# A change to a kernel

A Trainium2 kernel in raw Bass for eight cores. Each change is traced through the code before it is run; then its result is given, and at the end why.

## The inputs

From the reference program:

~~~python
D_MODEL = 1024
BATCH = 8
SEQ = 2048
DEPTH = 1
GDN_HEADS = 8
GDN_HEAD_DIM = 128
GDN_WIDTH = GDN_HEADS * GDN_HEAD_DIM
GDN_CONV = 4
CHUNK = 64
CONV_WIDTH = 1024
SHORT_CONV = 3
MIX_WIDTH = GDN_WIDTH + CONV_WIDTH
EPS = 1e-6
PROJ_SPLITS = (
    3 * GDN_WIDTH,
    GDN_WIDTH,
    GDN_HEADS,
    GDN_HEADS,
    CONV_WIDTH,
    CONV_WIDTH,
    CONV_WIDTH,
    CONV_WIDTH,
)
PROJ_WIDTH = sum(PROJ_SPLITS)
def setup_inputs(seed: int = 0) -> dict:
    key = jax.random.key(seed)
    ks = jax.random.split(key, 12)
    f32 = jnp.float32
    x = jax.random.normal(ks[0], (BATCH, SEQ, D_MODEL), f32)
    norm_in_w = 1.0 + 0.02 * jax.random.normal(ks[1], (DEPTH, D_MODEL), f32)
    w_in = jax.random.normal(ks[2], (DEPTH, D_MODEL, PROJ_WIDTH), f32) * D_MODEL ** -0.5
    conv_qkv_w = jax.random.normal(ks[3], (DEPTH, GDN_CONV, 3 * GDN_WIDTH), f32) * GDN_CONV ** -0.5
    A_log = jnp.log(jax.random.uniform(ks[4], (DEPTH, GDN_HEADS), f32, minval=1.0, maxval=16.0))
    dt = jnp.exp(jax.random.uniform(ks[5], (DEPTH, GDN_HEADS), f32,
                                    minval=math.log(1e-3), maxval=math.log(1e-1)))
    dt_bias = dt + jnp.log(-jnp.expm1(-dt))
    gdn_norm_w = 1.0 + 0.02 * jax.random.normal(ks[6], (DEPTH, GDN_HEAD_DIM), f32)
    conv_w = jax.random.normal(ks[7], (DEPTH, SHORT_CONV, CONV_WIDTH), f32) * SHORT_CONV ** -0.5
    conv_b = 0.01 * jax.random.normal(ks[8], (DEPTH, CONV_WIDTH), f32)
    w_out = jax.random.normal(ks[9], (DEPTH, MIX_WIDTH, D_MODEL), f32) * MIX_WIDTH ** -0.5
    final_norm_w = 1.0 + 0.02 * jax.random.normal(ks[10], (D_MODEL,), f32)
    return {"x": x, "norm_in_w": norm_in_w, "w_in": w_in, "conv_qkv_w": conv_qkv_w,
            "A_log": A_log, "dt_bias": dt_bias, "gdn_norm_w": gdn_norm_w,
            "conv_w": conv_w, "conv_b": conv_b, "w_out": w_out,
            "final_norm_w": final_norm_w}
~~~

## The kernel

This version passes the check below. Parts that the changes do not touch are left out, as marked.

~~~python
import numpy as np
from contextlib import ExitStack
import concourse.bass as bass
import concourse.mybir as mybir
from concourse.bass_utils import run_bass_kernel_spmd
F32 = mybir.dt.float32
BF16 = mybir.dt.bfloat16
F32R = mybir.dt.float32r
AF = mybir.ActivationFunctionType
ALU = mybir.AluOpType
L = 2048
D = 1024
NT = 16
EPS = 1e-6
NEG = -30000.0
NH = 8
NU = NH * 4
NXT = 6
T = 20.0
PROJ = {"k": 0.0, "q": 3.2, "v": 10.8}
CONV = {"k": 6.4, "q": 8.6, "v": 17.6}
Z_AT = 14.0
TURN_K, GRAM, QQ_AT, TURN_V = 11.0, 12.0, 17.2, 26.5
WINDOW = 25.0
SOLVE, BACK, SPREAD = 21.5, 33.0, 41.0
INV = {"Q": 44.6, "QT": 45.2, "Q2": 47.6, "QU": 48.2, "Q2T": 50.2, "Q2W": 52.4, "Q4T": 53.0, "Q4W": 55.8}
SCAN, TILE = 56.0, 5.0
OUT_AT, TURN_O = 87.4, 90.0
T_CONV = NU * T + 100.0
T_OUT = T_CONV + 128 * 2.0 + 10.0
def play(*streams):
    live = []
    for s in streams:
        at = next(s, None)
        if at is not None:
            live.append([at, len(live), s])
    while live:
        first = min(live, key=lambda e: (e[0], e[1]))
        at = next(first[2], None)
        if at is None:
            live.remove(first)
        else:
            first[0] = at
# ... lines 44 to 75 left out
BANKS = bank_table()
def chain_use(k, j, i):
    u = 12 * k + 3 * j + i
    return 5 + u % 2, u // 2
class Count:
    def __init__(self, sem):
        self.sem = sem
        self.n = 0
    def up(self, instruction):
        self.n += 1
        instruction.then_inc(self.sem, 1)
        return self.n
    def wait(self, engine):
        engine.wait_ge(self.sem, self.n)
def build_nc():
    nc = bass.Bass("TRN2", target_bir_lowering=False)
    def din(name, shape):
        return nc.dram_tensor(name, list(shape), F32, kind="ExternalInput").ap()
# ... lines 94 to 111 left out
    y_d = nc.dram_tensor("y", [L, D], F32, kind="ExternalOutput").ap()
    scr_g = nc.dram_tensor("scr_g", [NU, 512], F32, kind="Internal").ap()
    scr_x = nc.dram_tensor("scr_x", [2, 128, 512], F32, kind="Internal").ap()
    scr_uv = nc.dram_tensor("scr_uv", [2, 32, 512], F32, kind="Internal").ap()
# ... lines 116 to 118 left out
    def sb(name, shape, dt=F32):
        return es.enter_context(nc.sbuf_tensor("s_" + name, list(shape), dt))
    def sbe(name, shape, dt=F32):
        return esE.enter_context(nc.sbuf_tensor("s_" + name, list(shape), dt))
    def sbg(name, shape, dt=F32):
        return esG.enter_context(nc.sbuf_tensor("s_" + name, list(shape), dt))
    def sem(name):
        return es.enter_context(nc.semaphore(name))
# ... lines 127 to 130 left out
    identb = sb("identb", [128, 128], BF16)
    ltri = sb("ltri", [128, 128])
    ones = sb("ones", [128, 128])
    mneg = sb("mneg", [128, 128])
    offm = sb("offm", [128, 128])
    diagm = sb("diagm", [128, 128])
    id16 = sb("id16", [32, 16, 16])
# ... lines 138 to 147 left out
    PB = [es.enter_context(nc.psum_tensor(f"p_pb{i}", [128, 512], F32)) for i in range(8)]
# ... lines 149 to 160 left out
    AQ = sbg("AQ", [128, 4, 4, 128], F32R)
    Xoff = sbg("Xoff", [128, 2, 4, 128], F32R)
    Q1, Q1T, Q2, Q2T, Q4T = (sbg(n, [128, 4, 128], F32R) for n in ("Q1", "Q1T", "Q2", "Q2T", "Q4T"))
# ... lines 164 to 167 left out
    gc = sbg("gc", [128, 8, NT])
# ... lines 169 to 174 left out
    Grow = [sbg(f"Grow{i}", [128, 512]) for i in range(2)]
    td = sbg("td", [128, 512])
# ... lines 177 to 182 left out
    pk = sbg("pk", [128, NT])
    sk = sbg("sk", [128, NT])
    eq = sbg("eq", [128, NT])
    so = sbg("so", [128, NT])
    mo = sbg("mo", [128, NT])
    ro = sbg("ro", [128, NT])
    junk2 = sbg("junk2", [128, 4, 128])
    junk4 = sbg("junk4", [128, 4, 128])
    Xf = sbg("Xf", [128, 4, 128], F32R)
    Xb = sbg("Xb", [32, 16, 16])
    Uw = sbg("Uw", [32, 16, 16])
    tw = sbg("tw", [32, 16, 16])
    UVb = sbg("UVb", [32, 16, 2, 16])
    UVc = sbg("UVc", [128, 4, 2, 16])
    UV = sbg("UV", [128, 2, 4, 128], F32R)
    W = [sbg(f"W{i}", [128, 4, 128], F32R) for i in range(2)]
    Ks = [sbg(f"Ks{i}", [128, 4, 128], F32R) for i in range(4)]
    zt = [sbg(f"zt{i}", [128, 128], F32R) for i in range(2)]
    yv = [sbg(f"yv{i}", [128, 128], F32R) for i in range(2)]
    Sst = [sbg(f"S{i}", [128, 128], F32R) for i in range(2)]
    Ob = [sbg(f"Ob{i}", [128, 4, 128]) for i in range(2)]
    ob = [sbg(f"ob{i}", [128, 4, 128], BF16) for i in range(2)]
    esG.close()
    mixC = sb("mixC", [128, 8, L], BF16)
    Csb = [sb(f"Csb{i}", [128, 512]) for i in range(2)]
    xp3 = sb("xp3", [128, 514])
    acc3 = [sb(f"acc3{i}", [128, 512]) for i in range(2)]
    szc = [sb(f"szc{i}", [128, 512]) for i in range(2)]
    Bsb = [sb(f"Bsb{i}", [128, 512]) for i in range(2)]
    wo = sb("wo", [128, 16, D], BF16)
    fnwb = sb("fnwb", [128, D])
# ... lines 214 to 216 left out
    yt = [sb(f"yt{i}", [128, D]) for i in range(3)]
    st3 = sb("st3", [128, NT, 4])
    id_in, nw_in, c_sp, c_pool = sem("id_in"), sem("nw_in"), sem("c_sp"), sem("c_pool")
    x_in = [sem(f"x_in{i}") for i in range(NXT)]
    w_in = [sem(f"w_in{i}") for i in range(2)]
    wo_in = [sem(f"wo_in{i}") for i in range(4)]
    fn_in = sem("fn_in")
    xr_in = [sem(f"xr_in{i}") for i in range(3)]
    y_out = [sem(f"y_out{i}") for i in range(3)]
    g_out, x_out, xb_in, uv_out, uv_in = (sem(n) for n in ("g_out", "x_out", "xb_in", "uv_out", "uv_in"))
    gr_in = [sem(f"gr_in{i}") for i in range(2)]
    idb_ok, idr_ok, ones_ok, ea_ok = (sem(n) for n in ("idb_ok", "idr_ok", "ones_ok", "ea_ok"))
    sq1_ok, ms1_ok, rs1_ok, hb_ok, hp_full, hTa_ok, hTd_ok = (
        sem(n) for n in ("sq1_ok", "ms1_ok", "rs1_ok", "hb_ok", "hp_full", "hTa_ok", "hTd_ok"))
    bg_mm, bg_ok, beta_ok, dt_ok, sp_ok, g3_ok, gc_mm, gc_ok, gt_mm, gt_ok, ec_all, nec_ok, dl_ok, ed_all = (
        sem(n) for n in ("bg_mm", "bg_ok", "beta_ok", "dt_ok", "sp_ok", "g3_ok", "gc_mm", "gc_ok", "gt_mm", "gt_ok",
                         "ec_all", "nec_ok", "dl_ok", "ed_all"))
    full = [sem(f"b{i}_full") for i in range(8)]
    read = [sem(f"b{i}_read") for i in range(8)]
    tail_ok, dg_ok = sem("tail_ok"), sem("dg_ok")
    td_ok, dm_ok, ec_ok, qc_ok, nk_ok, pk_ok, sk_ok, xoff_ok, uvb_ok, uv_ok, s0_ok, osq_ok, mo_ok, ro_ok, ob_ok = (
        sem(n) for n in ("td_ok", "dm_ok", "ec_ok", "qc_ok", "nk_ok", "pk_ok", "sk_ok", "xoff_ok", "uvb_ok", "uv_ok", "s0_ok",
                         "osq_ok", "mo_ok", "ro_ok", "ob_ok"))
    xp30_ok, acc3_ok, mixc_ok, sq3_ok, ms3_ok, rs3_ok, y_ok = (
        sem(n) for n in ("xp30_ok", "acc3_ok", "mixc_ok", "sq3_ok", "ms3_ok", "rs3_ok", "y_ok"))
    own_act, own_dve, own_pool = sem("own_act"), sem("own_dve"), sem("own_pool")
    N_SP = 16 * 11
    N_POOL = 16
    def blk(tb):
        return slice(tb * 512, (tb + 1) * 512)
    def tok(t):
        return slice(t * 128, (t + 1) * 128)
    def bank(key):
        return PB[BANKS[key][0]]
    def wait_full(h, key):
        b, i = BANKS[key]
        h.wait_ge(full[b], i + 1)
    def wait_read(h, key):
        b, i = BANKS[key]
        h.wait_ge(read[b], i + 1)
    def wait_free(h, key):
        b, i = BANKS[key]
        if i:
            h.wait_ge(read[b], i)
    def filled(key, instruction):
        instruction.then_inc(full[BANKS[key][0]], 1)
    def taken(key, instruction):
        instruction.then_inc(read[BANKS[key][0]], 1)
    def wait_chain_full(h, k, j, i):
        b, c = chain_use(k, j, i)
        h.wait_ge(full[b], c + 1)
    def wait_chain_read(h, k, j, i):
        b, c = chain_use(k, j, i)
        h.wait_ge(read[b], c + 1)
    def wait_chain_free(h, k, j, i):
        b, c = chain_use(k, j, i)
        if c:
            h.wait_ge(read[b], c)
    def wait_state(h, k, j):
        if k % 4 == 0 and j == 0:
            h.wait_ge(s0_ok, k // 4 + 1)
        elif j:
            wait_chain_read(h, k, j - 1, 2)
        else:
            wait_chain_read(h, k - 1, 3, 2)
    with nc.Block() as block:
        @block.sync
        def _(sp):
            sp.dma_start(out=ident[:], in_=ident_d).then_inc(id_in, 16)
            for t in range(NXT):
                sp.dma_start(out=xt[t][:], in_=x_d[tok(t), :]).then_inc(x_in[t], 16)
                if t == 0:
                    sp.dma_start(out=nwb[:], in_=nw_d.partition_broadcast(128)).then_inc(nw_in, 16)
            for out, in_ in ((ltri[:], ltri_d), (mneg[:], mneg_d), (offm[:], offm_d), (diagm[:], diagm_d),
                             (id16[:].rearrange("p a b -> p (a b)"), id16_d), (gnw[:], gnw_d), (cqw[:], cqw_d), (cw[:], cw_d),
                             (cb[:], cb_d), (alog[:], alog_d.partition_broadcast(128)),
                             (dtb[:], dtb_d.partition_broadcast(128))):
                sp.dma_start(out=out, in_=in_).then_inc(c_sp, 16)
            for t in range(NXT, NT):
                sp.wait_ge(hb_ok, t - NXT + 1)
                sp.dma_start(out=xt[t % NXT][:], in_=x_d[tok(t), :]).then_inc(x_in[t % NXT], 16)
            sp.wait_ge(gt_ok, 1)
            sp.dma_start(out=scr_g.rearrange("n (t k) -> (n t) k", t=4), in_=gT[:]).then_inc(g_out, 16)
            sp.wait_ge(g_out, 16)
            def decay_rows(n):
                if n >= 2:
                    yield T * (n - 2) + WINDOW + 1.0
                    sp.wait_ge(ec_ok, n - 1)
                else:
                    yield T * (n - 3)
                sp.dma_start(out=Grow[n % 2][:], in_=scr_g[n:n + 1, :].partition_broadcast(128)).then_inc(gr_in[n % 2], 16)
            def blocks(n):
                s = n % 2
                yield T * n + 16.8
                wait_read(sp, ("G0", n))
                wait_read(sp, ("G1", n))
                sp.dma_start(out=scr_x[s], in_=Xf[:].rearrange("p t n -> p (t n)").bitcast(F32)).then_inc(x_out, 16)
                yield T * n + 18.8
                sp.wait_ge(x_out, 16 * (n + 1))
                for t in range(4):
                    diag = bass.AP(scr_x.tensor, s * 65536 + t * 128, [[16 * 512 + 16, 8], [512, 16], [1, 16]])
                    sp.dma_start(out=Xb[t * 8:(t + 1) * 8], in_=diag).then_inc(xb_in, 16)
                yield T * n + BACK + 0.1
                sp.wait_ge(uvb_ok, n + 1)
                sp.dma_start(out=scr_uv[s], in_=UVb[:].rearrange("p a u b -> p (a u b)")).then_inc(uv_out, 16)
                yield T * n + BACK + 2.2
                sp.wait_ge(uv_out, 16 * (n + 1))
                if n:
                    sp.wait_ge(uv_ok, 2 * n)
                rows = bass.AP(scr_uv.tensor, s * 16384, [[32, 128], [4096, 4], [1, 32]])
                sp.dma_start(out=UVc[:].rearrange("p t u b -> p t (u b)"), in_=rows).then_inc(uv_in, 16)
            play(*[f(n) for n in range(NU) for f in (decay_rows, blocks)])
            wait_read(sp, ("TU", NU - 1))
            sp.dma_start(out=fnwb[:], in_=fnw_d.partition_broadcast(128)).then_inc(fn_in, 16)
            for t in range(2):
                sp.dma_start(out=xr[t][:], in_=x_d[tok(t), :]).then_inc(xr_in[t], 16)
            for t in range(NT):
                if t + 2 < NT:
                    if t + 2 >= 3:
                        wait_read(sp, ("o0", t - 1))
                        wait_read(sp, ("o1", t - 1))
                    sp.dma_start(out=xr[(t + 2) % 3][:], in_=x_d[tok(t + 2), :]).then_inc(xr_in[(t + 2) % 3], 16)
                sp.wait_ge(y_ok, t + 1)
                sp.dma_start(out=y_d[tok(t), :], in_=yt[t % 3][:]).then_inc(y_out[t % 3], 16)
            for i in range(3):
                sp.wait_ge(y_out[i], 16 * len(range(i, NT, 3)))
        @block.gpsimd
        def _(pool):
# ... lines 345 to 347 left out
            def load_w(n):
                if 2 <= n <= NH + 1:
                    wait_full(pool, ("Z", 4 * (n - 2) + 3))
                elif n > NH + 1:
                    wait_full(pool, ("c3", 4 * (n - 2 - NH) + 3))
                pool.dma_start(out=wbuf[n % 2][:], in_=wsg_d[n].rearrange("(c p) n -> p c n", p=128)).then_inc(
                    w_in[n % 2], 16)
            def taps(hd, s):
                g = "qkv".index(s) * 8 + hd
                for j in range(4):
                    i = pool.tensor_scalar(out=dg[s][:, j, :], in0=ident[:], scalar1=cqw[:, j * 24 + g:j * 24 + g + 1],
                                           scalar2=1.0, op0=ALU.mult, op1=ALU.mult)
                i.then_inc(dg_ok, 1)
            def heads(n):
                for s in "kqv":
                    yield T * n + CONV[s] + 2.4
                    wait_full(pool, ("C" + s, n))
                    if n % 4 == 3:
                        pool.memset(xp[s][:, 0:3].bitcast(F32), 0.0).then_inc(tail_ok, 1)
                        if n + 1 < NU:
                            taps(n // 4 + 1, s)
                    else:
                        pool.tensor_copy(out=xp[s][:, 0:3], in_=xp[s][:, 512:515].bitcast(F32)).then_inc(tail_ok, 1)
            def weights(n):
                yield T * n + 18.5
                if n % 4 == 3:
                    load_w(n // 4 + 2)
            def decay_matrix(n):
                hd, tg = divmod(n, 4)
                yield T * (n - 1) + 11.4
                pool.wait_ge(gr_in[n % 2], 16 * (n // 2 + 1))
                if n:
                    pool.wait_ge(dm_ok, n)
                else:
                    pool.wait_ge(gc_ok, 2)
                    pool.wait_ge(c_sp, N_SP)
                own.up(pool.tensor_tensor(out=td[:].rearrange("p (t n) -> p t n", t=4),
                                          in0=Grow[n % 2][:].rearrange("p (t n) -> p t n", t=4),
                                          in1=gc[:, hd, 4 * tg:4 * tg + 4].unsqueeze(2).to_broadcast([128, 4, 128]),
                                          op=ALU.subtract))
                yield T * (n - 1) + 11.5
                own.wait(pool)
                pool.tensor_tensor(out=td[:].rearrange("p (t n) -> p t n", t=4), in0=td[:].rearrange("p (t n) -> p t n", t=4),
                                   in1=mneg[:].unsqueeze(1).to_broadcast([128, 4, 128]), op=ALU.add).then_inc(td_ok, 1)
            def gram(n):
                if n % 4 == 0:
                    yield T * n + SCAN - 0.9
                    if n:
                        wait_chain_read(pool, n - 1, 3, 2)
                    pool.memset(Sst[0][:].bitcast(F32), 0.0).then_inc(s0_ok, 1)
            def parts(n):
                yield T * n + 16.7
                wait_read(pool, ("G0", n))
                wait_read(pool, ("G1", n))
                if n >= 2:
                    wait_full(pool, ("QT", n - 2))
                pool.tensor_tensor(out=Xoff[:, n % 2, :, :], in0=Xf[:].bitcast(F32),
                                   in1=offm[:].unsqueeze(1).to_broadcast([128, 4, 128]), op=ALU.mult).then_inc(xoff_ok, 1)
                yield T * n + SOLVE
                if n:
                    pool.wait_ge(uv_out, 16 * n)
                own.up(pool.tensor_copy(out=Uw[:], in_=id16[:]))
                pool.wait_ge(xb_in, 64 * (n + 1))
                for i in range(15, 0, -1):
                    yield T * n + SOLVE + 0.75 * (16 - i)
                    own.wait(pool)
                    own.up(pool.tensor_tensor(out=tw[:, 0:i, i:16], in0=Xb[:, 0:i, i:i + 1].to_broadcast([32, i, 16 - i]),
                                              in1=Uw[:, i:i + 1, i:16].to_broadcast([32, i, 16 - i]), op=ALU.mult))
                    own.wait(pool)
                    own.up(pool.tensor_tensor(out=Uw[:, 0:i, i:16], in0=Uw[:, 0:i, i:16], in1=tw[:, 0:i, i:16],
                                              op=ALU.subtract))
                yield T * n + BACK
                own.wait(pool)
                pool.tensor_copy(out=UVb[:, :, 0, :], in_=Uw[:])
                pool.tensor_copy(out=UVb[:, :, 1, :], in_=Uw[:].rearrange("p a b -> p b a")).then_inc(uvb_ok, 1)
            def decayed(n):
                yield T * n + WINDOW + 2.5
                pool.wait_ge(ec_ok, n + 1)
                wait_read(pool, ("Cq", n))
                if n >= 3:
                    pool.wait_ge(full[7], n - 2)
                pool.tensor_tensor(out=qc[n % 3][:], in0=kq[:, n % 4, 1, :].bitcast(F32), in1=Ec[:],
                                   op=ALU.mult).then_inc(qc_ok, 1)
            load_w(0)
            load_w(1)
            pool.wait_ge(c_sp, N_SP)
            pool.wait_ge(id_in, 16)
            for s in "kqv":
                taps(0, s)
                pool.memset(xp[s][:, 0:3].bitcast(F32), 0.0).then_inc(tail_ok, 1)
            play(*[f(n) for n in range(NU) for f in (heads, weights, decay_matrix, gram, parts, decayed)])
            wait_read(pool, ("TU", NU - 1))
            for q4 in range(4):
                pool.dma_start(out=wo[:, q4 * 4:(q4 + 1) * 4, :],
                               in_=wout_d.rearrange("(g p) n -> p g n", p=128)[:, q4 * 4:(q4 + 1) * 4, :]).then_inc(
                    wo_in[q4], 16)
            for c in range(8):
                if c + 2 < 8 and c >= 0:
                    pass
                if c:
# ... lines 448 to 451 left out
                for tb in range(4):
# ... lines 453 to 457 left out
                    wait_read(pool, ("c3", n))
                    own.wait(pool)
                    pool.tensor_tensor(out=mixC[:, c, blk(tb)], in0=acc3[a][:], in1=szc[a][:],
                                       op=ALU.mult).then_inc(mixc_ok, 1)
        @block.tensor
        def _(pe):
# ... lines 464 to 482 left out
            def decays():
                g3f = g3[:].rearrange("p h t -> p (h t)")
                yield 3.0
                pe.wait_ge(c_sp, N_SP)
                pe.wait_ge(ones_ok, 1)
                pe.wait_ge(g3_ok, 8)
                pe.matmul(PB[6][:, 0:128], lhsT=ltri[:], rhs=g3f, start=True, stop=True)
                pe.matmul(PB[6][:, 128:256], lhsT=ones[:], rhs=g3f, start=True, stop=True).then_inc(gc_mm, 1)
                yield 6.0
                pe.wait_ge(gc_ok, 2)
                pe.transpose(out=PB[7][:, 0:128], in_=gc[:].rearrange("p h t -> p (h t)"), identity=ident[:]).then_inc(gt_mm, 1)
            def project(n):
# ... lines 495 to 497 left out
                def projection(s):
                    key = ("P" + s, n)
                    for c in range(8):
                        yield T * n + PROJ[s] + 0.4 * c
                        if c == 0:
                            if s == "k" and tb == 0:
                                pe.wait_ge(w_in[hd % 2], 16 * (hd // 2 + 1))
                            wait_free(pe, key)
                        i = pe.matmul(bank(key)[:, :], lhsT=w[:, c, col[s]:col[s] + 128], rhs=hT[:, c, blk(tb)],
                                      start=(c == 0), stop=(c == 7))
                    filled(key, i)
                def conv(s):
                    key = ("C" + s, n)
                    for j in range(4):
                        yield T * n + CONV[s] + 0.55 * j
                        if j == 0:
                            pe.wait_ge(dg_ok, 3 * hd + "kqv".index(s) + 1)
                            pe.wait_ge(tail_ok, 3 * n + "kqv".index(s) + 1)
                            wait_read(pe, ("P" + s, n))
                            wait_free(pe, key)
                        i = pe.matmul(bank(key)[:, :], lhsT=dg[s][:, j, :], rhs=xp[s][:, j:j + 512], start=(j == 0), stop=(j == 3))
                    filled(key, i)
# ... lines 520 to 534 left out
            def gram(n):
                r = n % 4
                yield T * n + TURN_K
                key = ("KT", n)
                wait_read(pe, ("Ck", n))
                wait_free(pe, key)
                for j in range(4):
                    i = pe.matmul(bank(key)[:, tok(j)], lhsT=kq[:, r, 0, tok(j)], rhs=identr[:], start=True, stop=True)
                filled(key, i)
                for half in range(2):
                    yield T * n + GRAM + 0.4 * half
                    key = ("G%d" % half, n)
                    if half == 0:
                        wait_read(pe, ("Cq", n))
                    wait_free(pe, key)
                    for jj in range(2):
                        j = tok(2 * half + jj)
                        i = pe.matmul(bank(key)[:, jj * 256:(jj + 1) * 256].rearrange("p (a n) -> p a n", a=2),
                                      lhsT=kq[:, r, 0, j], rhs=kq[:, r, :, j], start=True, stop=True)
                    filled(key, i)
                yield T * n + QQ_AT
                key = ("QQ", n)
                wait_free(pe, key)
                for j in range(4):
                    i = pe.matmul(bank(key)[:, tok(j)], lhsT=kq[:, r, 1, tok(j)], rhs=kq[:, r, 1, tok(j)], start=True, stop=True)
                filled(key, i)
                yield T * n + TURN_V
                key = ("VT", n)
                wait_read(pe, ("Cv", n))
                wait_free(pe, key)
                for j in range(4):
                    i = pe.matmul(bank(key)[:, tok(j)], lhsT=vT[:, tok(j)], rhs=identr[:], start=True, stop=True)
                filled(key, i)
            def invert(n):
                u, v, xo, w = UV[:, 0, :, :], UV[:, 1, :, :], Xoff[:, n % 2, :, :], W[n % 2]
                def four(name, left, right):
                    wait_free(pe, (name, n))
                    for j in range(4):
                        i = pe.matmul(bank((name, n))[:, tok(j)], lhsT=left[:, j, :], rhs=right[:, j, :], start=True, stop=True)
                    filled((name, n), i)
# ... lines 575 to 589 left out
                yield T * n + INV["Q2W"]
                wait_read(pe, ("QU", n))
                wait_read(pe, ("Q2T", n))
                four("Q2W", Q2T, w)
                yield T * n + INV["Q4T"]
                wait_read(pe, ("Q2", n))
                four("Q4T", Q2, Q2T)
                yield T * n + INV["Q4W"]
                wait_read(pe, ("Q2W", n))
                wait_read(pe, ("Q4T", n))
                four("Q4W", Q4T, w)
            def scan(n):
                r = n % 4
                for j in range(4):
# ... lines 604 to 609 left out
                    wait_chain_free(pe, n, j, 0)
                    pe.matmul(PB[b][:, 0:128], lhsT=kq[:, r, 0, tok(j)], rhs=s[:], start=True, stop=True).then_inc(full[b], 1)
                    yield at + 1.5
                    b, _ = chain_use(n, j, 1)
                    wait_chain_read(pe, n, j, 0)
                    if j == 0:
                        wait_read(pe, ("Q4W", n))
                    wait_chain_free(pe, n, j, 1)
                    pe.matmul(PB[b][:, 0:128], lhsT=W[n % 2][:, j, :], rhs=zt[j % 2][:], start=True, stop=True).then_inc(full[b], 1)
                    yield at + 3.0
                    b, _ = chain_use(n, j, 2)
                    wait_chain_read(pe, n, j, 1)
                    wait_chain_free(pe, n, j, 2)
                    pe.matmul(PB[b][:, 0:128], lhsT=Ks[r][:, j, :], rhs=yv[j % 2][:], start=True, stop=True).then_inc(full[b], 1)
                    yield at + 3.3
                    if j == 0:
                        pe.wait_ge(qc_ok, n + 1)
                        if n:
                            pe.wait_ge(read[7], n)
                    pe.matmul(PB[7][:, tok(j)], lhsT=qc[n % 3][:, tok(j)], rhs=s[:], start=True, stop=False)
                    i = pe.matmul(PB[7][:, tok(j)], lhsT=AQ[:, r, j, :], rhs=yv[j % 2][:], start=False, stop=True)
                i.then_inc(full[7], 1)
            def turn(n):
                yield T * n + TURN_O
                key = ("TU", n)
                pv = bank(key)[:, 0:256].bitcast(BF16)
                pe.wait_ge(ob_ok, n + 1)
                wait_free(pe, key)
                for j in range(4):
                    i = pe.transpose(out=pv[:, tok(j)], in_=ob[n % 2][:, j, :], identity=identb[:])
                filled(key, i)
            play(decays(), *[f(n) for n in range(NU) for f in (project, gram, invert, scan, turn)])
            for c in range(8):
                n = NH + c
                pe.wait_ge(w_in[n % 2], 16 * (n // 2 + 1))
                for tb in range(4):
                    for i4, col in enumerate((128, 256, 0, 384)):
                        key = ("c%d" % i4, 4 * c + tb)
                        wait_free(pe, key)
# ... lines 649 to 652 left out
            for t in range(NT):
                if t == 0:
                    wait_read(pe, ("TU", NU - 1))
                if t % 4 == 0:
                    pe.wait_ge(mixc_ok, 28 + t // 4 + 1)
# ... lines 658 to 667 left out
        def _(act):
            own = Count(own_act)
            def squares(t):
                act.wait_ge(x_in[t % NXT], 16 * (t // NXT + 1))
                act.activation(out=junk[:], in_=xt[t % NXT][:], func=AF.Square, accum_out=st1[:, t, 0:1]).then_inc(sq1_ok, 1)
                act.wait_ge(ms1_ok, t + 1)
                own.up(act.activation(out=st1[:, t, 2:3], in_=st1[:, t, 1:2], func=AF.Ln))
                own.wait(act)
                act.activation(out=st1[:, t, 3:4], in_=st1[:, t, 2:3], func=AF.Exp, scale=-0.5).then_inc(rs1_ok, 1)
            def turned_in(t):
                pv = PB[t % 2][:, :].bitcast(BF16).rearrange("p (c n) -> p c n", c=8)
                act.wait_ge(hp_full, t + 1)
                act.copy(out=hT[:, 0:4, tok(t)], in_=pv[:, 0:4, :]).then_inc(hTa_ok, 1)
            squares(0)
            squares(1)
# ... lines 683 to 687 left out
            turned_in(NT - 1)
            act.wait_ge(c_sp, N_SP)
            act.activation(out=nexpA[:], in_=alog[:], func=AF.Exp).then_inc(ea_ok, 1)
            act.wait_ge(bg_mm, 1)
            act.copy(out=bg[:].rearrange("p t n -> p (t n)"), in_=PB[5][:, 0:256]).then_inc(bg_ok, 1)
            act.wait_ge(dt_ok, 8)
            own.up(act.activation(out=tmpb[:], in_=tmpb[:], func=AF.Exp))
# ... lines 695 to 712 left out
            def project(n):
                r = n % 4
                def shifted(s):
                    wait_full(act, ("P" + s, n))
                    if n:
                        act.wait_ge(tail_ok, 3 * n + "kqv".index(s) + 1)
                    taken(("P" + s, n), act.copy(out=xp[s][:, 3:515], in_=bank(("P" + s, n))[:, :]))
# ... lines 720 to 737 left out
                if n >= 4:
                    act.wait_ge(ob_ok, n - 3)
                taken(("Z", n), act.activation(out=zs[:, 4 * r:4 * r + 4, :].rearrange("p a n -> p (a n)"),
                                               in_=bank(("Z", n))[:, :], func=AF.Silu))
# ... lines 742 to 746 left out
            def window(n):
# ... lines 748 to 756 left out
                if 0 <= n < NU:
                    own.wait(act)
                    act.activation(out=sk[:, h], in_=sk[:, h], func=AF.Exp, scale=0.5).then_inc(sk_ok, 1)
                if n >= 3:
                    own.wait(act)
                    act.activation(out=ro[:, o], in_=ro[:, o], func=AF.Exp, scale=-0.5).then_inc(ro_ok, 1)
                if n + 1 < NU:
                    act.wait_ge(td_ok, n + 2)
                    if n >= 1:
                        wait_read(act, ("G1", n - 1))
                    act.activation(out=Dm[(n + 1) % 2][:], in_=td[:], func=AF.Exp).then_inc(dm_ok, 1)
                if 0 <= n < NU:
                    act.wait_ge(gr_in[n % 2], 16 * (n // 2 + 1))
                    if n:
                        act.wait_ge(qc_ok, n)
                    act.activation(out=Ec[:], in_=Grow[n % 2][:], func=AF.Exp).then_inc(ec_ok, 1)
            def invert(n):
                for name, tile, at in (("Q", Q1, INV["Q"] + 0.8), ("QT", Q1T, INV["QT"] + 0.8), ("Q2", Q2, INV["Q2"] + 0.8),
                                       ("Q2T", Q2T, INV["Q2T"] + 0.7), ("Q4T", Q4T, INV["Q4T"] + 0.7)):
                    yield T * n + at
                    wait_full(act, (name, n))
                    taken((name, n), act.copy(out=tile[:].rearrange("p t n -> p (t n)"), in_=bank((name, n))[:, :]))
            def scan(n):
                r = n % 4
                for j in range(4):
                    yield T * n + SCAN + TILE * j + 2.1
                    b, _ = chain_use(n, j, 1)
                    wait_chain_full(act, n, j, 1)
                    act.wait_ge(pk_ok, n + 1)
                    act.mul(out=yv[j % 2][:], in_=PB[b][:, 0:128], mul=pk[:, 4 * r + j:4 * r + j + 1]).then_inc(read[b], 1)
                yield T * n + SCAN + 20.0
                act.wait_ge(read[7], n + 1)
                for j in range(4):
                    act.activation(out=junk2[:, j, :], in_=Ob[n % 2][:, j, :], func=AF.Square,
                                   accum_out=so[:, 4 * r + j:4 * r + j + 1]).then_inc(osq_ok, 1)
            def turned(n):
                hd, tg = divmod(n, 4)
                yield T * n + TURN_O + 0.6
                wait_full(act, ("TU", n))
                taken(("TU", n), act.mul(out=mixT[:, hd, blk(tg)], in_=bank(("TU", n))[:, 0:256].bitcast(BF16), mul=gnw[:, 0:1]))
            play(*[window(n) for n in range(-1, NU + 3)], *[f(n) for n in range(NU) for f in (project, invert, scan, turned)])
            for n in range(32):
                a = n % 2
# ... lines 800 to 810 left out
            for t in range(NT):
                wait_read(act, ("o0", t))
                wait_read(act, ("o1", t))
                act.activation(out=junk3[:], in_=rr[t % 2][:], func=AF.Square, accum_out=st3[:, t, 0:1]).then_inc(sq3_ok, 1)
                act.wait_ge(ms3_ok, t + 1)
                own.up(act.activation(out=st3[:, t, 2:3], in_=st3[:, t, 1:2], func=AF.Ln))
                own.wait(act)
                act.activation(out=st3[:, t, 3:4], in_=st3[:, t, 2:3], func=AF.Exp, scale=-0.5).then_inc(rs3_ok, 1)
        @block.vector
        def _(dve):
            own = Count(own_dve)
            dve.wait_ge(id_in, 16)
            dve.tensor_copy(out=identb[:], in_=ident[:]).then_inc(idb_ok, 1)
            dve.tensor_copy(out=identr[:], in_=ident[:]).then_inc(idr_ok, 1)
            def squares(t):
                dve.wait_ge(sq1_ok, t + 1)
                dve.tensor_scalar(out=st1[:, t, 1:2], in0=st1[:, t, 0:1], scalar1=1.0 / D, scalar2=EPS, op0=ALU.mult,
                                  op1=ALU.add).then_inc(ms1_ok, 1)
            def turned_in(t):
                pv = PB[t % 2][:, :].bitcast(BF16).rearrange("p (c n) -> p c n", c=8)
                dve.wait_ge(hTa_ok, t + 1)
                dve.tensor_copy(out=hT[:, 4:8, tok(t)], in_=pv[:, 4:8, :]).then_inc(hTd_ok, 1)
            squares(0)
            squares(1)
# ... lines 835 to 864 left out
            def gram(n):
# ... lines 866 to 884 left out
                own.up(dve.tensor_scalar(out=tk[:, h], in0=nk[:, h], scalar1=EPS, scalar2=None, op0=ALU.add))
                own.wait(dve)
                own.up(dve.reciprocal(out=tk[:, h], in_=tk[:, h]))
                own.wait(dve)
                dve.tensor_tensor(out=pk[:, h], in0=tk[:, h], in1=beta[:, hd, h], op=ALU.mult).then_inc(pk_ok, 1)
                for half in range(2):
                    yield T * n + GRAM + 2.3 + 0.9 * half
                    key = ("G%d" % half, n)
                    if half == 0:
                        dve.wait_ge(pk_ok, n + 1)
                        dve.wait_ge(dm_ok, n + 1)
                        if n:
                            dve.wait_ge(x_out, 16 * n)
                            dve.wait_ge(xoff_ok, n)
                        if n >= 4:
# ... lines 900 to 917 left out
                yield T * n + QQ_AT + 1.2
                wait_read(dve, key)
                own.up(dve.tensor_scalar(out=eq[:, h], in0=nq[:, h], scalar1=EPS, scalar2=128.0 * EPS, op0=ALU.add, op1=ALU.mult))
                yield T * n + TURN_V + 0.9
                key = ("VT", n)
                wait_full(dve, key)
                dve.wait_ge(sk_ok, n + 1)
                taken(key, dve.tensor_tensor(out=Vs[:, n % 3, :, :], in0=bank(key)[:, :].rearrange("p (t n) -> p t n", t=4),
                                             in1=sk[:, h].unsqueeze(2).to_broadcast([128, 4, 128]), op=ALU.mult))
            def spread(n):
                for u in (1, 0):
                    yield T * n + SPREAD + 0.7 * (1 - u)
                    dve.wait_ge(uv_in, 16 * (n + 1))
                    if n:
                        wait_read(dve, ("QU", n - 1))
                    dve.tensor_tensor(out=UV[:, u, :, :].rearrange("p t (b n) -> p t b n", b=8),
                                      in0=UVc[:, :, u, :].unsqueeze(2).to_broadcast([128, 4, 8, 16]),
                                      in1=diagm[:].rearrange("p (b n) -> p b n", b=8).unsqueeze(1).to_broadcast([128, 4, 8, 16]),
                                      op=ALU.mult).then_inc(uv_ok, 1)
            def invert(n):
                w = W[n % 2][:].rearrange("p t n -> p (t n)")
                for name in ("QU", "Q2W", "Q4W"):
                    yield T * n + INV[name] + 0.7
                    wait_full(dve, (name, n))
                    if name == "QU":
                        taken((name, n), dve.tensor_tensor(out=w, in0=UV[:, 0, :, :].rearrange("p t n -> p (t n)").bitcast(F32),
                                                           in1=bank((name, n))[:, :], op=ALU.subtract))
                    else:
                        wait_read(dve, ("QU" if name == "Q2W" else "Q2W", n))
                        taken((name, n), dve.tensor_tensor(out=w, in0=w.bitcast(F32), in1=bank((name, n))[:, :], op=ALU.add))
            def scan(n):
                hd, r = divmod(n, 4)
                h = slice(4 * r, 4 * r + 4)
                for j in range(4):
# ... lines 952 to 958 left out
                    dve.scalar_tensor_tensor(out=zt[j % 2][:], in0=PB[b][:, 0:128], scalar=nec[:, hd, t:t + 1],
                                             in1=Vs[:, n % 3, j, :].bitcast(F32), op0=ALU.mult, op1=ALU.add).then_inc(read[b], 1)
                    yield at + 3.8
                    b, _ = chain_use(n, j, 2)
                    wait_state(dve, n, j)
                    wait_chain_full(dve, n, j, 2)
                    if j:
                        wait_chain_full(dve, n, j, 2)
                    dve.scalar_tensor_tensor(out=Sst[(t + 1) % 2][:], in0=Sst[t % 2][:].bitcast(F32), scalar=egl[:, hd, t:t + 1],
                                             in1=PB[b][:, 0:128], op0=ALU.mult, op1=ALU.add).then_inc(read[b], 1)
                yield T * n + SCAN + 19.2
                dve.wait_ge(full[7], n + 1)
                if n >= 2:
                    dve.wait_ge(ob_ok, n - 1)
                dve.tensor_copy(out=Ob[n % 2][:].rearrange("p t n -> p (t n)"), in_=PB[7][:, :]).then_inc(read[7], 1)
                yield T * n + SCAN + 22.5
                dve.wait_ge(osq_ok, 4 * (n + 1))
                own.wait(dve)
                dve.scalar_tensor_tensor(out=mo[:, h], in0=so[:, h], scalar=1.0 / 128, in1=eq[:, h], op0=ALU.mult,
                                         op1=ALU.add).then_inc(mo_ok, 1)
                yield T * n + OUT_AT
                dve.wait_ge(ro_ok, n + 1)
                wait_read(dve, ("Z", n))
                if n >= 2:
                    wait_full(dve, ("TU", n - 2))
                for j in range(4):
                    i = dve.scalar_tensor_tensor(out=ob[n % 2][:, j, :], in0=Ob[n % 2][:, j, :],
                                                 scalar=ro[:, 4 * r + j:4 * r + j + 1], in1=zs[:, 4 * r + j, :], op0=ALU.mult,
                                                 op1=ALU.mult)
                i.then_inc(ob_ok, 1)
            play(*[f(n) for n in range(NU) for f in (gram, spread, invert, scan)])
            for n in range(32):
                c, tb = divmod(n, 4)
                a = n % 2
                key = ("c1", n)
                wait_full(dve, key)
                wait_read(dve, ("c0", n))
                if tb == 0:
                    dve.wait_ge(xp30_ok, c + 1)
                else:
# ... lines 999 to 1005 left out
                for j in (1, 0):
                    own.wait(dve)
                    own.up(dve.scalar_tensor_tensor(out=acc3[a][:], in0=xp3[:, j:j + 512], scalar=cw[:, j * 8 + c:j * 8 + c + 1],
                                                    in1=acc3[a][:], op0=ALU.mult, op1=ALU.add))
                own.wait(dve)
                dve.tensor_copy(out=xp3[:, 0:2], in_=xp3[:, 512:514]).then_inc(acc3_ok, 1)
            dve.wait_ge(fn_in, 16)
            for t in range(NT):
# ... lines 1014 to 1020 left out
                dve.tensor_scalar(out=st3[:, t, 1:2], in0=st3[:, t, 0:1], scalar1=1.0 / D, scalar2=EPS, op0=ALU.mult,
                                  op1=ALU.add).then_inc(ms3_ok, 1)
                dve.wait_ge(rs3_ok, t + 1)
                if t >= 3:
# ... lines 1025 to 1029 left out
_NC_CACHE = {}
def _host_layout(inputs):
# ... lines 1032 to 1034 left out
    for hd in range(8):
# ... lines 1036 to 1048 left out
    mneg = np.where(i[None, :] >= i[:, None], 0.0, NEG).astype(f)
    offm = (i[None, :] // 16 > i[:, None] // 16).astype(f)
    diagm = (i[None, :] // 16 == i[:, None] // 16).astype(f)
    id16 = np.tile(np.eye(16, dtype=f).reshape(1, 256), (32, 1))
# ... lines 1053 to 1063 left out
def kernel(**inputs):
    x = np.asarray(inputs["x"], dtype=np.float32)
    common = _host_layout(inputs)
    if "nc" not in _NC_CACHE:
        _NC_CACHE["nc"] = build_nc()
    nc = _NC_CACHE["nc"]
    in_maps = [dict(common, x=np.ascontiguousarray(x[b])) for b in range(8)]
    res = run_bass_kernel_spmd(nc, in_maps, core_ids=list(range(8)))
    return np.stack([np.asarray(r["y"], dtype=np.float32) for r in res.results], axis=0)
~~~

## The check

Each version is built for the chip and then run in the instruction-level simulator with its race detector on. The run must end, and the outputs must be finite and agree with the reference within bounds. A version can fail by a data race, a semaphore race, a deadlock, NaN or inf, wrong values, a read of memory that it has not written, or a refusal by the build. The simulator fills memory that was never written with NaN and refuses most reads of bytes that still belong to an earlier tile.

## Change 1, to the kernel above

~~~diff
--- before.py
+++ after.py
@@ -22,9 +22,9 @@
 Z_AT = 14.0
 TURN_K, GRAM, QQ_AT, TURN_V = 11.0, 12.0, 17.2, 26.5
 WINDOW = 25.0
-SOLVE, BACK, SPREAD = 21.5, 33.0, 41.0
-INV = {"Q": 44.6, "QT": 45.2, "Q2": 47.6, "QU": 48.2, "Q2T": 50.2, "Q2W": 52.4, "Q4T": 53.0, "Q4W": 55.8}
-SCAN, TILE = 56.0, 5.0
+SOLVE, BACK, SPREAD = 21.5, 37.5, 45.0
+INV = {"Q": 49.1, "QT": 49.7, "Q2": 52.1, "QU": 52.7, "Q2T": 54.7, "Q2W": 56.9, "Q4T": 57.5, "Q4W": 60.3}
+SCAN, TILE = 60.0, 5.0
 OUT_AT, TURN_O = 87.4, 90.0
 T_CONV = NU * T + 100.0
 T_OUT = T_CONV + 128 * 2.0 + 10.0
@@ -189,10 +189,9 @@
     junk2 = sbg("junk2", [128, 4, 128])
     junk4 = sbg("junk4", [128, 4, 128])
     Xf = sbg("Xf", [128, 4, 128], F32R)
-    Xb = sbg("Xb", [32, 16, 16])
-    Uw = sbg("Uw", [32, 16, 16])
+    Xb = [sbg(f"Xb{i}", [32, 16, 16]) for i in range(2)]
     tw = sbg("tw", [32, 16, 16])
-    UVb = sbg("UVb", [32, 16, 2, 16])
+    UVb = [sbg(f"UVb{i}", [32, 16, 2, 16]) for i in range(2)]
     UVc = sbg("UVc", [128, 4, 2, 16])
     UV = sbg("UV", [128, 2, 4, 128], F32R)
     W = [sbg(f"W{i}", [128, 4, 128], F32R) for i in range(2)]
@@ -200,8 +199,8 @@
     zt = [sbg(f"zt{i}", [128, 128], F32R) for i in range(2)]
     yv = [sbg(f"yv{i}", [128, 128], F32R) for i in range(2)]
     Sst = [sbg(f"S{i}", [128, 128], F32R) for i in range(2)]
-    Ob = [sbg(f"Ob{i}", [128, 4, 128]) for i in range(2)]
-    ob = [sbg(f"ob{i}", [128, 4, 128], BF16) for i in range(2)]
+    Ob = sbg("Ob", [128, 4, 128])
+    ob = sbg("ob", [128, 4, 128], BF16)
     esG.close()
     mixC = sb("mixC", [128, 8, L], BF16)
     Csb = [sb(f"Csb{i}", [128, 512]) for i in range(2)]
@@ -312,14 +311,16 @@
                 wait_read(sp, ("G1", n))
                 sp.dma_start(out=scr_x[s], in_=Xf[:].rearrange("p t n -> p (t n)").bitcast(F32)).then_inc(x_out, 16)
                 yield T * n + 18.8
+                if n >= 2:
+                    sp.wait_ge(uvb_ok, n - 1)
                 sp.wait_ge(x_out, 16 * (n + 1))
                 for t in range(4):
                     diag = bass.AP(scr_x.tensor, s * 65536 + t * 128, [[16 * 512 + 16, 8], [512, 16], [1, 16]])
-                    sp.dma_start(out=Xb[t * 8:(t + 1) * 8], in_=diag).then_inc(xb_in, 16)
-                yield T * n + BACK + 0.1
+                    sp.dma_start(out=Xb[s][t * 8:(t + 1) * 8], in_=diag).then_inc(xb_in, 16)
+                yield T * n + BACK + 1.7
                 sp.wait_ge(uvb_ok, n + 1)
-                sp.dma_start(out=scr_uv[s], in_=UVb[:].rearrange("p a u b -> p (a u b)")).then_inc(uv_out, 16)
-                yield T * n + BACK + 2.2
+                sp.dma_start(out=scr_uv[s], in_=UVb[s][:].rearrange("p a u b -> p (a u b)")).then_inc(uv_out, 16)
+                yield T * n + BACK + 4.0
                 sp.wait_ge(uv_out, 16 * (n + 1))
                 if n:
                     sp.wait_ge(uv_ok, 2 * n)
@@ -372,23 +373,6 @@
                 yield T * n + 18.5
                 if n % 4 == 3:
                     load_w(n // 4 + 2)
-            def decay_matrix(n):
-                hd, tg = divmod(n, 4)
-                yield T * (n - 1) + 11.4
-                pool.wait_ge(gr_in[n % 2], 16 * (n // 2 + 1))
-                if n:
-                    pool.wait_ge(dm_ok, n)
-                else:
-                    pool.wait_ge(gc_ok, 2)
-                    pool.wait_ge(c_sp, N_SP)
-                own.up(pool.tensor_tensor(out=td[:].rearrange("p (t n) -> p t n", t=4),
-                                          in0=Grow[n % 2][:].rearrange("p (t n) -> p t n", t=4),
-                                          in1=gc[:, hd, 4 * tg:4 * tg + 4].unsqueeze(2).to_broadcast([128, 4, 128]),
-                                          op=ALU.subtract))
-                yield T * (n - 1) + 11.5
-                own.wait(pool)
-                pool.tensor_tensor(out=td[:].rearrange("p (t n) -> p t n", t=4), in0=td[:].rearrange("p (t n) -> p t n", t=4),
-                                   in1=mneg[:].unsqueeze(1).to_broadcast([128, 4, 128]), op=ALU.add).then_inc(td_ok, 1)
             def gram(n):
                 if n % 4 == 0:
                     yield T * n + SCAN - 0.9
@@ -404,22 +388,22 @@
                 pool.tensor_tensor(out=Xoff[:, n % 2, :, :], in0=Xf[:].bitcast(F32),
                                    in1=offm[:].unsqueeze(1).to_broadcast([128, 4, 128]), op=ALU.mult).then_inc(xoff_ok, 1)
                 yield T * n + SOLVE
-                if n:
-                    pool.wait_ge(uv_out, 16 * n)
-                own.up(pool.tensor_copy(out=Uw[:], in_=id16[:]))
+                x, u = Xb[n % 2], UVb[n % 2][:, :, 0, :]
+                if n >= 2:
+                    pool.wait_ge(uv_out, 16 * (n - 1))
+                own.up(pool.tensor_copy(out=u, in_=id16[:]))
                 pool.wait_ge(xb_in, 64 * (n + 1))
                 for i in range(15, 0, -1):
-                    yield T * n + SOLVE + 0.75 * (16 - i)
+                    yield T * n + SOLVE + (16 - i)
                     own.wait(pool)
-                    own.up(pool.tensor_tensor(out=tw[:, 0:i, i:16], in0=Xb[:, 0:i, i:i + 1].to_broadcast([32, i, 16 - i]),
-                                              in1=Uw[:, i:i + 1, i:16].to_broadcast([32, i, 16 - i]), op=ALU.mult))
+                    own.up(pool.tensor_tensor(out=tw[:, 0:i, i:16], in0=x[:, 0:i, i:i + 1].to_broadcast([32, i, 16 - i]),
+                                              in1=u[:, i:i + 1, i:16].to_broadcast([32, i, 16 - i]), op=ALU.mult))
                     own.wait(pool)
-                    own.up(pool.tensor_tensor(out=Uw[:, 0:i, i:16], in0=Uw[:, 0:i, i:16], in1=tw[:, 0:i, i:16],
+                    own.up(pool.tensor_tensor(out=u[:, 0:i, i:16], in0=u[:, 0:i, i:16], in1=tw[:, 0:i, i:16],
                                               op=ALU.subtract))
                 yield T * n + BACK
                 own.wait(pool)
-                pool.tensor_copy(out=UVb[:, :, 0, :], in_=Uw[:])
-                pool.tensor_copy(out=UVb[:, :, 1, :], in_=Uw[:].rearrange("p a b -> p b a")).then_inc(uvb_ok, 1)
+                pool.tensor_copy(out=UVb[n % 2][:, :, 1, :], in_=u.rearrange("p a b -> p b a")).then_inc(uvb_ok, 1)
             def decayed(n):
                 yield T * n + WINDOW + 2.5
                 pool.wait_ge(ec_ok, n + 1)
@@ -435,7 +419,7 @@
             for s in "kqv":
                 taps(0, s)
                 pool.memset(xp[s][:, 0:3].bitcast(F32), 0.0).then_inc(tail_ok, 1)
-            play(*[f(n) for n in range(NU) for f in (heads, weights, decay_matrix, gram, parts, decayed)])
+            play(*[f(n) for n in range(NU) for f in (heads, weights, gram, parts, decayed)])
             wait_read(pool, ("TU", NU - 1))
             for q4 in range(4):
                 pool.dma_start(out=wo[:, q4 * 4:(q4 + 1) * 4, :],
@@ -636,7 +620,7 @@
                 pe.wait_ge(ob_ok, n + 1)
                 wait_free(pe, key)
                 for j in range(4):
-                    i = pe.transpose(out=pv[:, tok(j)], in_=ob[n % 2][:, j, :], identity=identb[:])
+                    i = pe.transpose(out=pv[:, tok(j)], in_=ob[:, j, :], identity=identb[:])
                 filled(key, i)
             play(decays(), *[f(n) for n in range(NU) for f in (project, gram, invert, scan, turn)])
             for c in range(8):
@@ -787,7 +771,7 @@
                 yield T * n + SCAN + 20.0
                 act.wait_ge(read[7], n + 1)
                 for j in range(4):
-                    act.activation(out=junk2[:, j, :], in_=Ob[n % 2][:, j, :], func=AF.Square,
+                    act.activation(out=junk2[:, j, :], in_=Ob[:, j, :], func=AF.Square,
                                    accum_out=so[:, 4 * r + j:4 * r + j + 1]).then_inc(osq_ok, 1)
             def turned(n):
                 hd, tg = divmod(n, 4)
@@ -924,6 +908,17 @@
                 dve.wait_ge(sk_ok, n + 1)
                 taken(key, dve.tensor_tensor(out=Vs[:, n % 3, :, :], in0=bank(key)[:, :].rearrange("p (t n) -> p t n", t=4),
                                              in1=sk[:, h].unsqueeze(2).to_broadcast([128, 4, 128]), op=ALU.mult))
+            def decay_matrix(n):
+                hd, tg = divmod(n, 4)
+                yield T * (n - 1) + 11.4
+                dve.wait_ge(gr_in[n % 2], 16 * (n // 2 + 1))
+                if n:
+                    dve.wait_ge(dm_ok, n)
+                for j in range(4):
+                    i = dve.scalar_tensor_tensor(out=td[:, tok(j)], in0=Grow[n % 2][:, tok(j)],
+                                                 scalar=gc[:, hd, 4 * tg + j:4 * tg + j + 1], in1=mneg[:], op0=ALU.subtract,
+                                                 op1=ALU.add)
+                i.then_inc(td_ok, 1)
             def spread(n):
                 for u in (1, 0):
                     yield T * n + SPREAD + 0.7 * (1 - u)
@@ -968,9 +963,9 @@
                                              in1=PB[b][:, 0:128], op0=ALU.mult, op1=ALU.add).then_inc(read[b], 1)
                 yield T * n + SCAN + 19.2
                 dve.wait_ge(full[7], n + 1)
-                if n >= 2:
-                    dve.wait_ge(ob_ok, n - 1)
-                dve.tensor_copy(out=Ob[n % 2][:].rearrange("p t n -> p (t n)"), in_=PB[7][:, :]).then_inc(read[7], 1)
+                if n:
+                    dve.wait_ge(ob_ok, n)
+                dve.tensor_copy(out=Ob[:].rearrange("p t n -> p (t n)"), in_=PB[7][:, :]).then_inc(read[7], 1)
                 yield T * n + SCAN + 22.5
                 dve.wait_ge(osq_ok, 4 * (n + 1))
                 own.wait(dve)
@@ -979,14 +974,14 @@
                 yield T * n + OUT_AT
                 dve.wait_ge(ro_ok, n + 1)
                 wait_read(dve, ("Z", n))
-                if n >= 2:
-                    wait_full(dve, ("TU", n - 2))
-                for j in range(4):
-                    i = dve.scalar_tensor_tensor(out=ob[n % 2][:, j, :], in0=Ob[n % 2][:, j, :],
+                if n:
+                    wait_full(dve, ("TU", n - 1))
+                for j in range(4):
+                    i = dve.scalar_tensor_tensor(out=ob[:, j, :], in0=Ob[:, j, :],
                                                  scalar=ro[:, 4 * r + j:4 * r + j + 1], in1=zs[:, 4 * r + j, :], op0=ALU.mult,
                                                  op1=ALU.mult)
                 i.then_inc(ob_ok, 1)
-            play(*[f(n) for n in range(NU) for f in (gram, spread, invert, scan)])
+            play(*[f(n) for n in range(NU) for f in (gram, decay_matrix, spread, invert, scan)])
             for n in range(32):
                 c, tb = divmod(n, 4)
                 a = n % 2
~~~

### Trace

**Step 1. The diff, hunk by hunk.**
- Constants: `BACK` 33.0→37.5, `SPREAD` 41→45, every `INV` entry +4.5, `SCAN` 56→60. These set the issue order of each engine's stream through `play`.
- Buffers: `Xb` and `UVb` become pairs, `Uw` goes, `Ob` and `ob` become single.
- SP `blocks`: new `uvb_ok, n - 1` wait before the `Xb[s]` DMAs. The `UVb[s]` store moves to `BACK + 1.7`, and the `UVc` load to `BACK + 4.0`.
- Pool: `decay_matrix` removed; the solve works in `UVb[n % 2][:, :, 0, :]` with steps 1.0 apart and waits `uv_out, 16 * (n - 1)`.
- PE and ACT: `ob` and `Ob` lose their index.
- DVE: new `decay_matrix`, and changed `Ob`/`ob` waits.

**Step 2. Space and operands.** Per partition: Xb +1024, Uw −1024, UVb +2048, Ob −2048, ob −1024 bytes. The net is −1024, so space is no issue. `u` is a [32,16,16] view with row step 32 elements, and `u.rearrange("p a b -> p b a")` is a legal strided read. The final copy reads plane 0 and writes plane 1, which are disjoint.

**Step 3. DVE `decay_matrix`: waits lost with the move.** The Pool version waited `gc_ok, 2` and `c_sp, N_SP` at n = 0. Does DVE read `gc` and `mneg` unordered? It waits `gr_in[0]` ≥ 16. SP issues that DMA after `sp.wait_ge(gt_ok, 1)`, which needs the PE transpose signalled by `gt_mm`. PE passed `pe.wait_ge(c_sp, N_SP)` and `pe.wait_ge(gc_ok, 2)` before it. The chain covers both tensors, taking `gt_ok` as following `gt_mm` (that line is left out).

The overwrite of `td` waits `dm_ok, n`, which ACT raises after reading the previous `td`. Grow[n%2] is overwritten for n+2 after `ec_ok, n + 1`; ACT reaches Ec(n) only after Dm(n), which waited `td_ok, n + 1`. The arithmetic (Grow − gc) + mneg is unchanged. `td_ok` sits on the fourth of four DVE instructions; the Trainium skill gives VectorE a strict FIFO whose next operation starts after the pipe drains.

**Step 4. Can that DVE wait deadlock?** decay_matrix(1) sits at 11.4 and needs `dm_ok` 1 from window(−1), and `gr_in[1]` from SP at −40. decay_matrix(n) sits at T(n−1)+11.4; its rows are issued at T(n−1)+6 and, for n ≥ 2, Dm(n−1) comes from window(n−2) near T(n−1)+5. For n ≥ 2 each source is earlier in nominal time. Parts of `window` are left out; the printed waits show no cycle.

**Step 5. Single `Ob` and `ob`.** The copy for n sits at T·n+79.2 and waits `ob_ok, n`, raised by the ob product of n−1 at T·n+67.4. That product follows mo(n−1), which waited `osq_ok, 4n`, so ACT's reads are finished too. The `ob` write at T·n+87.4 waits `("TU", n - 1)` full, and PE issues that at T·n+70. Both reuses are ordered and point backward in nominal time.

**Step 6. Shifted scan and inverse.** Q4W is at 60.3, its DVE add at 61.0, and its first PE use at SCAN+1.5 = 61.5 behind `wait_read(pe, ("Q4W", n))`. The state memset at 59.1 needs the previous chain read at T·n+58.8. The `mo` result at 82.5 precedes window(n+3) near 85. `qc` for n at 27.5 needs `full[7]` from scan(n−3), at about 18.3. `bank_table` is left out, so whether bank order follows the new constants is not visible.

**Step 7. UVb pair.** Solve(n) overwrites UVb[n%2] after `uv_out` ≥ 16(n−1), meaning stores 0..n−2. Could store n−1 supply those counts? SP waits `uv_out, 16 * (n + 1)` after each store and before the next one (41.5 against 59.2), so only one store is in flight. That count is unambiguous.

**Step 8. Xb pair: data.** The DMAs into Xb[s] for n wait `uvb_ok, n - 1`, so solve(n−2) has finished reading the slot. For n = 2 the value is 1, solve 0. `scr_x[s]` is rewritten at T·n+16.8; by T·n−0.8 SP has waited `uvb_ok, n - 1`, which follows Pool's wait for Xb(n−2). The bytes are protected.

**Step 9. Xb pair: the one semaphore `xb_in`.** All loads still use `.then_inc(xb_in, 16)`, four per n, and Pool waits `xb_in, 64 * (n + 1)`. In the old order SP waited `uvb_ok, n + 1` at T·n+33.1, before issuing Xb(n+1) at T·n+38.8. That wait proved that Pool had passed its xb_in wait for n.

Now the same wait sits at T·n+37.5+1.7 = 39.2, after 38.8. For n = 0, SP issues Xb(0) at 18.8, then Grow rows at 26, the Xf store at 36.8, and Xb(1) at 38.8. For n+1 = 1 the new `if n >= 2` wait does not even run. Eight DMAs can therefore have been issued while Pool waits for 64 out of a possible 128.

**Step 10. Does another wait close it?** Something implying to SP that Pool passed T·n+21.5 would. Its waits between the two groups are: `uvb_ok, n` (solve n−1, ended at T·n+17.5), `uv_out` and `uv_ok` for n−1 and earlier, `ec_ok, n + 1`, the G reads of n+1, and `x_out`.

- `ec_ok, n + 1` needs `qc_ok, n`, Pool's decayed(n−1) at T·n+7.5.
- The G reads of n+1 need `xoff_ok, n + 1` (Pool at T·n+16.7). They also need convolutions whose `tail_ok` comes from heads(n) at 8.8, 11.0 and 20.0.
- `load_w` and `taps` for the next head are at or before T·n+20.
- The state memset for scan n−2 is at T·n+19.1; the one for n−1 is at 39.1, after the issue.

Each Pool signal found precedes T·n+21.5. SP itself never waits on `xb_in`. For n ≥ 2 the new guard `uvb_ok, n - 1` applied to n+1 gives `uvb_ok, n`, which is solve n−1 only. A middle trip, n = 10: Pool waits 704 while Xb(11) may already be adding towards 768.

**Step 11. Does queue order rescue it?** The Trainium skill's DMA page says completion is not FIFO per issuing engine, and that two in-flight DMAs sharing a semaphore let a later one's early increments fill an earlier one's count. It asks for one semaphore per in-flight slot. Xb now has two slots and `xb_in` is still one. In nominal timing Xb(n) lands long before, so values would likely be right; the ordering is still absent.

**Step 12. Weighing.** Space, the moved decay matrix and the single output buffers close. The fault is that different increments can meet Pool's `xb_in` wait, from n = 0 on. A race detector working by ordering should report a semaphore race first. The remaining doubt is whether it credits same-queue DMAs with order, plus the unseen bank table.

Verdict before the run: it fails with a semaphore race (chance of passing: 22 in 100).

### Result

The version failed with a semaphore race.

~~~text
SemaphoreRace: SP (I-104) increments semaphore 125:xb_in from 64 to 80 and is not ordered after Pool (I-707)'s wait for it >= 64, which can be met by SP (I-94) (incremented it to 16), SP (I-95) (incremented it to 32), SP (I-96) (incremented it to 48), SP (I-97) (incremented it to 64) and also by SP (I-95) (incremented it to 32), SP (I-96) (incremented it to 48), SP (I-97) (incremented it to 64) and this update: on hardware the wait may pass after either.
~~~

## Trying a fix

Step 9 found it: I-94 to I-97 are the four Xb(0) loads behind Pool's wait for 64, and I-104 is likely the first Xb(1) load, lifting xb_in from 64 to 80. Each Xb slot needs its own semaphore, which keeps both loads in flight.

~~~diff
--- before.py
+++ after.py
@@ -223,5 +223,6 @@
     xr_in = [sem(f"xr_in{i}") for i in range(3)]
     y_out = [sem(f"y_out{i}") for i in range(3)]
-    g_out, x_out, xb_in, uv_out, uv_in = (sem(n) for n in ("g_out", "x_out", "xb_in", "uv_out", "uv_in"))
+    g_out, x_out, uv_out, uv_in = (sem(n) for n in ("g_out", "x_out", "uv_out", "uv_in"))
+    xb_in = [sem(f"xb_in{i}") for i in range(2)]
     gr_in = [sem(f"gr_in{i}") for i in range(2)]
     idb_ok, idr_ok, ones_ok, ea_ok = (sem(n) for n in ("idb_ok", "idr_ok", "ones_ok", "ea_ok"))
@@ -317,5 +318,5 @@
                 for t in range(4):
                     diag = bass.AP(scr_x.tensor, s * 65536 + t * 128, [[16 * 512 + 16, 8], [512, 16], [1, 16]])
-                    sp.dma_start(out=Xb[s][t * 8:(t + 1) * 8], in_=diag).then_inc(xb_in, 16)
+                    sp.dma_start(out=Xb[s][t * 8:(t + 1) * 8], in_=diag).then_inc(xb_in[s], 16)
                 yield T * n + BACK + 1.7
                 sp.wait_ge(uvb_ok, n + 1)
@@ -393,5 +394,5 @@
                     pool.wait_ge(uv_out, 16 * (n - 1))
                 own.up(pool.tensor_copy(out=u, in_=id16[:]))
-                pool.wait_ge(xb_in, 64 * (n + 1))
+                pool.wait_ge(xb_in[n % 2], 64 * (n // 2 + 1))
                 for i in range(15, 0, -1):
                     yield T * n + SOLVE + (16 - i)
~~~

Loads for n+2 reuse a semaphore only after SP waits `uvb_ok, n + 1`, which Pool raises after its wait for n. Slot counts are 64, 128 and so on, matching `64 * (n // 2 + 1)`. One more semaphore is needed and no tile space. The stores and loads on `uv_out` and `uv_in` remain ordered by their own waits. The main doubt is a hidden fault in the left-out bank table or window lines. Chance of passing: 87 in 100.

The patched version passed the check.

The pass confirms the forecast: with a semaphore per slot the race is gone, and no second fault showed behind it; it was not run on a chip. The patch cures the fault and gives up nothing of the change except one semaphore more; the load of one slot may still overlap the solve of the other. "Each Xb slot needs its own semaphore" is too strong: an SP wait on `uvb_ok` for the previous solve would also order the loads, but would give up that overlap.

## Why change 1 failed

For a wait for at least a count, an increment that it did not count, and that could help to meet it in place of one that it did, must be ordered after the wait, or after the increments that it did count. Before the change, SP's wait for `uvb_ok, n + 1` at T·n+33.1 put the next loads behind Pool's wait.

Chip harm is unclear and not run. The Trainium skill's DMA page warns that DMAs in flight sharing a semaphore can release a wait early. It also says a completion increment lands after every earlier write of its engine, so SP's `x_out` wait before Xb(1) may order Xb(0) there. For the increments on `xb_in` the checker grants no such order.

The trace in hindsight. The forecasts were right. Steps 9 and 10 decided the case, and both hold in that conclusion.

Step 3 overstates in "whose next operation starts after the pipe drains": the VectorE page adds that an operation which is not held starts earlier. Step 10 lists one signal too many: the printed G matmuls of n+1 use k and q only, and Cv(n+1) is issued after them, so these lines show no need of the tail at 20.0. That changes nothing, since 20.0 also precedes 21.5. Step 8's "The bytes are protected" leans on Pool's `xb_in` wait, which step 9 then shows to be unsound. Step 11's "the ordering is still absent" is shown for the checker only: the step does not weigh the ordered increments of the `x_out` store.

Steps 3, 4, 6 and 10 rest partly on left-out lines (`gt_ok`, `window`, the start of `scan`, `gram`), step 6 also on the bank table. The result settles step 12's first doubt: placing these DMAs on one queue did not satisfy the checker. The pass of the patched version clears the bank-order doubt for that simulator.

To carry over. When a buffer filled by DMA is doubled and the producer's later wait moves behind the next load, check whether that wait also kept the next load's increments off the shared semaphore. If so, either put a wait that follows the consumer's wait in front of the next load, or, to keep the loads overlapping, give each slot its own semaphore and confirm that reuse of the slot waits for its consumer.
